# A change to a kernel

A Trainium2 kernel in raw Bass. Each change is traced through the code before it is run; then its result is given, and at the end why.

## The inputs

From the reference program:

~~~python
D_MODEL = 1024
BATCH = 1
SEQ = 1024
DEPTH = 2
DEC_BATCH = 8
DEC_SEQ = 4
PAST_LEN = 1024
PAGE_SIZE = 128
HEAD_DIM = 64
FOX_H = 8
RWKV_H = 4
RET_H = 4
FOX_W = FOX_H * HEAD_DIM
RWKV_W = RWKV_H * HEAD_DIM
RET_W = RET_H * HEAD_DIM
MIX_W = FOX_W + RWKV_W + RET_W
RWKV_LORA_W = 32
RWKV_LORA_A = 32
RWKV_LORA_G = 64
FOX_PROJ = 3 * FOX_W + FOX_H
RWKV_PROJ = 3 * RWKV_W + RWKV_LORA_W + RWKV_LORA_A + RWKV_LORA_G
RET_PROJ = 4 * RET_W
PROJ_W = FOX_PROJ + RWKV_PROJ + RET_PROJ
D_FF = -(-8 * D_MODEL // (3 * 256)) * 256
Q_BLOCK = 128
RET_CHUNK = 128
ROPE_BASE = 10000.0
NORM_EPS = 1e-6
RWKV_GN_EPS = 64e-5
RET_GN_EPS = 1e-5
FORGET_BIAS_LO = 1.0
FORGET_BIAS_HI = 4.0
RWKV_W0_CENTER = -2.0
kernel_name = 'fox_rwkv7_retention_hybrid_step'
F32 = jnp.float32
~~~

The reference program's inputs, by name, type and shape:

~~~text
x_prompt: float32 [1, 1024, 1024]
x_sample: float32 [8, 4, 1024]
cache_fox_k: float32 [2, 80, 128, 8, 64]
cache_fox_v: float32 [2, 80, 128, 8, 64]
cache_fox_logf: float32 [2, 80, 128, 8]
state_rwkv: float32 [2, 8, 4, 64, 64]
state_rwkv_shift: float32 [2, 8, 896]
state_ret: float32 [2, 8, 4, 64, 64]
page_table: int32 [8, 8]
ln_mix_g: float32 [2, 1024]
w_in: float32 [2, 1024, 3464]
fox_qn_g: float32 [2, 64]
fox_kn_g: float32 [2, 64]
fox_f_b: float32 [2, 8]
rwkv_mu: float32 [2, 896]
rwkv_w0: float32 [2, 256]
rwkv_w2: float32 [2, 32, 256]
rwkv_a0: float32 [2, 256]
rwkv_a2: float32 [2, 32, 256]
rwkv_g2: float32 [2, 64, 256]
rwkv_k_k: float32 [2, 256]
rwkv_k_a: float32 [2, 256]
rwkv_r_k: float32 [2, 4, 64]
rwkv_lnx_w: float32 [2, 256]
rwkv_lnx_b: float32 [2, 256]
ret_gn_w: float32 [2, 256]
w_out: float32 [2, 1024, 1024]
ln_ffn_g: float32 [2, 1024]
w_gate: float32 [2, 1024, 2816]
w_up: float32 [2, 1024, 2816]
w_down: float32 [2, 2816, 1024]
~~~

## The kernel

This version passes the check below. Parts that the changes do not touch are left out, as marked.

~~~python
from contextlib import ExitStack
import concourse.bass as bass
from concourse import mybir
F32 = mybir.dt.float32
ALU = mybir.AluOpType
ACT = mybir.ActivationFunctionType
AX = mybir.AxisListType
D = 1024
T = 1024
DEPTH = 2
DB, TS = 8, 4
NPG, PG = 8, 128
HD = 64
FH, RH, EH = 8, 4, 4
FW, RW, EW = FH * HD, RH * HD, EH * HD
RPROJ = 3 * RW + 128
FF = 2816
N_POOL = DB * NPG * 5 // 4
# ... lines 19 to 30 left out
C_R = 3 * FW + FH
# ... lines 32 to 43 left out
for _name, _w in (("ident", P), ("blk", P), ("rot", P),
# ... lines 45 to 47 left out
                  ("s_sel", 2 * P), ("s_req", 2 * DB), ("s_fmask", TS), ("s_tok", 4 * TS), ("s_head", FH),
# ... lines 49 to 79 left out
def build(nc, I, O, decay_rows):
    ctx = ExitStack()
    with ctx:
        def sb(name, shape):
            return ctx.enter_context(nc.sbuf_tensor(name, shape, F32))
        def sem(name):
            return ctx.enter_context(nc.semaphore(name))
# ... lines 87 to 103 left out
        ptab = ctx.enter_context(nc.sbuf_tensor("ptab", [1, DB * NPG], mybir.dt.int32))
# ... lines 105 to 217 left out
        FB = 16384
        fz = region((sil, 0), NT)[0:FH]
        fe = region((sil, NT), NT)[0:FH]
        ncr = region((sil, 0), T)[0:FH]
        lft = region((big, FB + 840), (NTT + 1) * FH)
# ... lines 223 to 237 left out
        NP = NPG * PG
        HPG = NPG // 2
# ... lines 240 to 254 left out
        lfp = region((big, FB + 912), NPG, DB * FH)
        assert FB + 912 + NPG * DB * FH <= mixB0 - NT
# ... lines 257 to 264 left out
        pts = hT[:, 4, 0:NPG * PG].rearrange("p (j r) -> p j r", j=NPG)
# ... lines 266 to 275 left out
        scomb[1].append(sx_last)
        silu = sil[:, :].rearrange("p (c i t) -> p c i t", c=2, i=4)
        xkeep = nc.dram_tensor("x_kept", (KT, P, NT), F32, kind="Internal").ap()
        def left(u):
            a, b = ring[:, 2 * u, :, :], ring[:, 2 * u + 1, :, :]
            s1, s2, s4 = scomb[u]
            return {"P1": a[:, 0:4, :], "P2": a[:, 4:8, :], "P3": s4, "P4": b[:, 4:8, :], "P5": s1, "P6": s2, "P7": b[:, 0:4, :]}
        def right(c):
            lo, hi = slice(TP * c, TP * c + TP), slice(NH + TP * c, NH + TP * c + TP)
            return {"P1": hT[:, 0:4, lo], "P2": hT[:, 4:8, lo], "P3": hT[:, 4:8, hi], "P4": tcomb[:, 2, :, lo],
                    "P5": hT[:, 0:4, hi], "P6": tcomb[:, 1, :, lo], "P7": tcomb[:, 0, :, lo]}
        nsq = region((sil, 0), 2, NT)
        nrs = hT[:, 7, 0:TP]
        xstage = region((big, 0), NTT + 1, D)
        xsq = [region((sil, NT * i), KT, P) for i in range(2)]
        ytile = region((big, 2 * D), KT, P)
        yrows = region((big, 3 * D), 2, D)
        consts_in = sem("consts_in")
        x_in = [sem(f"x_in{t}") for t in range(NTT + 1)]
        x_sq, x_sum = sem("x_squared"), sem("x_summed")
        params_in, cols_ready = sem("params_in"), sem("vectors_ready")
        cols_in = [sem("vectors_in0"), sem("vectors_in1")]
        loaded = [sem(f"loaded{i}") for i in range(RING)]
        down_loaded = [sem(f"down_loaded{i}") for i in range(2)]
        gemm_done = sem("gemm_done")
        evac = [sem("evac0"), sem("evac1")]
        xt_pe, xt_ev = sem("xt_pe"), sem("xt_ev")
        n_pe, n_dve, n_act = sem("norm_pe"), sem("norm_dve"), sem("norm_act")
        out_done = sem("out_done")
        zero_done = sem("zero_done")
        shift_in, shift_out = sem("shift_in"), sem("shift_out")
        pr_dve, pr_act, pr_pe = sem("prep_dve"), sem("prep_act"), sem("prep_pe")
        rw_dve, rw_act, rw_pe, rw_pool = sem("rwkv_dve"), sem("rwkv_act"), sem("rwkv_pe"), sem("rwkv_pool")
        rm_dve = sem("rwkv_masked")
        rn_dve, rn_act, rn_pe, rn_pool = (sem(f"rwkv_out_{x}") for x in ("dve", "act", "pe", "pool"))
        rp_dve, rp_act, rp_pe, rv_act = sem("operands_dve"), sem("operands_act"), sem("operands_pe"), sem("operands_tok")
        rs_dve, rs_act, rs_pe, rs_in, rs_out = (sem(f"rsample_{x}") for x in ("dve", "act", "pe", "in", "out"))
        re_in, re_out, re_dve, re_act, re_pe = (sem(f"ret_{x}") for x in ("in", "out", "dve", "act", "pe"))
        rt_dve, rt_act, rt_pe, rt_pool = (sem(f"retchunk_{x}") for x in ("dve", "act", "pe", "pool"))
        rq_dve, rq_pe, ret_rows, ret_rows_out = sem("retscores_dve"), sem("retscores_pe"), sem("ret_rows"), sem("ret_rows_out")
        fn_dve, fn_act, fn_pe = (sem(f"foxnorm_{x}") for x in ("dve", "act", "pe"))
        fg_dve, fg_act, fg_pe = (sem(f"gate_{x}") for x in ("dve", "act", "pe"))
        fp_dve, fp_act, fp_pe, fp_pool = (sem(f"foxprompt_{x}") for x in ("dve", "act", "pe", "pool"))
        fp_ncb = [sem(f"decay_rows_in{u}") for u in range(4)]
        ko_free = sem("fox_k_stored")
        fs_dve, fs_pe = sem("foxsample_dve"), sem("foxsample_pe")
# ... lines 322 to 328 stand in the diff
        table_in, lft_out = sem("table_in"), sem("log_gates_out")
        ro_pe, ro_act, ro_out = sem("rstate_pe"), sem("rstate_act"), sem("rstate_out")
        one_done = sem("one_done")
# ... lines 332 to 338 stand in the diff
            return evac[j % 2], l * HALF + j // 2 + 2
        def job_psum(j):
            s = 3 * (j % 2)
            return ps[:, s:s + 3, 0:TB]
        def job_psum_tm(j):
            s = 3 * (j % 2)
            return ps[:, s:s + 3, :].rearrange("p a (b c) -> p (a b) c", c=P)
        NRM_DVE = Steps(*names("sq", KT), *names("h", KT))
        NRM_PE = Steps(*names("sum", KT), "rows")
        NRM_ACT = Steps("ln", "rstd")
        ROW = (6, 2, 3, 0, 1, 4, 5)
        CHUNKS = ((0, 360), (360, 720), (720, XW))
        PR_DVE = Steps("zero", "cum0", "st0", "kac", "diff6", "xs6", "diff2", "xs2", "kk0", "ksq0", "diff3", "xs3", "kk1", "ksq1",
                       "kmul0", "k2_0", "diff0", "xs0", *names("kmax", 2, 3), "kmul1", "k2_1", "diff1", "xs1",
                       "kkn0", "bv0", "kkn1", "bv1", "diff4", "xs4", "diff5", "xs5")
        PR_ACT = Steps("tanh", "sg", *names("w0", 3), *names("a0", 3), *names("w1", 3), *names("a1", 3), "ln0", "rn0", "ln1", "rn1")
        PR_PE = Steps(*names("w0", 3), *names("a0", 3), *names("w1", 3), *names("a1", 3), *names("ss", 2, 3))
        RW_POOL = Steps("vs", "sg")
        RP_DVE = Steps("cum0", "cum1", "kp", "kn", "B", "K", "rk2", "A", "R", "dend", "sm0", "sm1")
        RP_ACT = Steps("e0", "e1", "pi0", "pi1", "fm")
        RP_PE = Steps("Lab", "L", "Lk", "tr")
        RM_DVE = Steps("DT", "Lrb", "D", "Z1", "N", "Lak", "Lrk")
        RW_DVE = Steps("Z2", "D8", "Z3", "Z4", "QT", "Y0", "Q2T", "Y1", "Y2", "X0a", "X0b", "s0", "sf0", "sf1")
        RW_ACT = Steps("D2", "D2T", "D4", "D4T", "g", "Q", "M", "Q2", "Q4", "TT", "U", "Y")
        RN_DVE = Steps(*names("bn", 4), *names("ag", 4), *names("yn", 4), "yw", "yb", "yg")
        RN_ACT = Steps("ln", "rstd", "ro")
        RN_PE = Steps("ro")
        RN_POOL = Steps("bv", "bb")
        RV_ACT = Steps("vbk", "bon")
        RW_PE = Steps("D2", "D2T", "D4", "D4T", "Z2", "D8", "Z3", "g", "Z4", "Q", "QT", "M",
                      "Q2", "Q2T", "Q4", "Y1", "Y2", "X0", "TT", "U", "Y", "dS")
        RS_DVE = Steps("zero", "cum0", "cum1", "cum2", "cum3", "A0", "A1", "R", "B", "K", "rk2", "vs", "sg", "aex", "rex", "sts",
                       "D", "DT", "Z1", "Lrb", "Lak", "Lrk", "Z2", "X0", *names("uex", 4), *names("vex", 4), "s0", "sf",
                       *names("bn", 4), *names("ag", 4), *names("yn", 4), "yw", "yb", *names("bo", 4), "yg")
        RS_ACT = Steps("e5", "pi5", "vbk", "bon", "D2", "U", "ln", "rstd", "ro", "nat")
        RS_PE = Steps("st", "L", "tr", "D2", "Z2", "g", "X0", "U", "Y", "dS", "ro", "nat")
        NORM4 = (*names("bn", 4), *names("ag", 4), *names("yn", 4), "yw", "yg")
        RE_DVE = Steps("R", *[f"{a}{i}" for i in range(4) for a in ("xc", "ts", "add")],
                       "xcs0", "xcs1", "tss0", "tss1", "adds", "qd", "qex", *names("vex", 4), "st", "kd", "R0", "R1", *NORM4)
        RE_PE = Steps(*names("rot", 4), "rots", "kt", "O", "dR", "ro")
        RE_ACT = Steps("ln", "rstd", "ro")
        RT_POOL = Steps("qd")
        RQ_PE = Steps("kt")
        RQ_DVE = Steps("st", "kd")
        RT_DVE = Steps("R0", "R1", *NORM4, first=3)
# ... lines 384 to 432 left out
        w_in = I["w_in"]
        @block.sync
        def _(sp):
            def w_block(l, w, c, kt=KT):
                return w[bass.ds(l, 1), :, bass.ds(c, P)].rearrange("a (k p) c -> p (a k) c", p=P)
            def load(l, j, src):
                sp.dma_start(ring[:, j % RING, :, :], src).then_inc(loaded[j % RING], 16)
            def free(l, j):
                sp.wait_ge(gemm_done, l * PJOBS + j - RING + 1)
                sp.sem_inc(passed, 1)
            for t in range(0, NTT, 2):
                sp.dma_start(xstage[:, t, :], I["x_prompt"][0, P * t:P * t + P, :]).then_inc(x_in[t], 16)
            sp.dma_start(xstage[0:NS, NTT, :], I["x_sample"].rearrange("b t d -> (b t) d")).then_inc(x_in[NTT], 16)
            RFC = [C_R + P * m for m in ROW] + [C_FL]
            load(0, 0, w_block(0, w_in, RFC[0]))
            vecs = (("ln_mix", "ln_mix_g", 8), ("ln_ffn", "ln_ffn_g", 8), ("mu", "rwkv_mu", 7), ("w0", "rwkv_w0", 2),
                    ("a0", "rwkv_a0", 2), ("kk", "rwkv_k_k", 2), ("ka", "rwkv_k_a", 2))
            sp.wait_ge(one_done, 3)
            def parameters(i):
                with nc.allow_non_contiguous_dma("short parameter vectors"):
                    for name, src, n in vecs:
                        c = COLS[name][0]
                        sp.dma_start(cols_all[:, i, c:c + n], I[src][i, :].rearrange("(m p) -> p m", p=P)).then_inc(cols_in[i], 16)
                    for h in range(RH):
                        r = slice(HD * (h % 2), HD * (h % 2) + HD)
                        sp.dma_start(cols_all[r, i, COLS["rk"][0] + h:COLS["rk"][0] + h + 1], I["rwkv_r_k"][i, h, :].unsqueeze(1)).then_inc(cols_in[i], 16)
                    for name, src in (("qn", "fox_qn_g"), ("kn", "fox_kn_g")):
                        for k in range(2):
                            sp.dma_start(cols_all[HD * k:HD * k + HD, i, COLS[name][0]:COLS[name][0] + 1], I[src][i, :].unsqueeze(1)).then_inc(cols_in[i], 16)
                    sp.dma_start(cols_all[0:FH, i, COLS["fb"][0]:COLS["fb"][0] + 1], I["fox_f_b"][i, :].unsqueeze(1)).then_inc(cols_in[i], 16)
            parameters(0)
            for j in range(1, RING):
                load(0, j, w_block(0, w_in, RFC[j]))
            parameters(1)
            with sp.Fori(0, DEPTH) as l:
                for j in range(RING, 8):
                    free(l, j)
                    load(l, j, w_block(l, w_in, RFC[j]))
                for j0, c0_, n in ((J_FQ, C_FQ, 4), (J_EQ, C_EQ, 4), (J_EV, C_EV, 4), (J_FK, C_FK, 4), (J_FV, C_FV, 4)):
                    for j in range(j0, j0 + n):
                        free(l, j)
                        load(l, j, w_block(l, w_in, c0_ + P * (j - j0)))
                sp.wait_ge(table_in, 16)
                sp.wait_ge(re_act, RE_ACT.at(l, "ro"))
                sp.sem_inc(passed, 1)
                def half(n_, seqs):
                    g, a, keys = n_ // 4, n_ % 2, n_ % 4 < 2
                    kind, done = ("cache_fox_k", key_in) if keys else ("cache_fox_v", value_in)
                    for b in seqs:
                        for j in range(0, HPG, 2):
# ... lines 483 to 488 stand in the diff
                half(2, range(1))
                sp.wait_ge(fp_dve, FP_DVE.at(l, "1o"))
                sp.wait_ge(fg_dve, FG_DVE.at(l, "vn"))
                sp.wait_ge(fp_pool, FP_POOL.at(l, "v3"))
                sp.wait_ge(fox_out, l * 16 + 16)
                sp.wait_ge(fox_out2, l * 16 + 16)
# ... lines 495 to 500 stand in the diff
                sp.wait_ge(fp_dve, FP_DVE.at(l, "3o"))
                sp.wait_ge(lft_out, l * 32 + 32)
                sp.wait_ge(ko_out, l * 80 + 80)
                sp.sem_inc(passed, 1)
                half(1, range(2, 4))
                half(2, range(3, 4))
                for n_, it, done in ((3, 2 * l, "T33"), (4, 2 * l, "T73"), (5, 2 * l, "V0"), (6, 2 * l, "V1"), (7, 2 * l + 1, "T33")):
                    sp.wait_ge(fgr_pe, G_PE.at(it, done))
                    sp.sem_inc(passed, 1)
                    half(n_, range(4))
                for j in range(J_OUT, J_OUT + RING):
                    if j == J_OUT + RING - 1:
                        sp.wait_ge(fgr_pe, G_PE.at(l * 2 + 1, "V0"))
                    sp.sem_inc(passed, 1)
                    free(l, j)
                    load(l, j, w_block(l, I["w_out"], P * (j - J_OUT)))
                for j in range(J_OUT + RING, J_FF):
                    free(l, j)
                    load(l, j, w_block(l, I["w_out"], P * (j - J_OUT)))
                def pair(q, u):
                    load(l, u, w_block(l, I["w_gate" if u < 2 else "w_up"], q * (2 * P) + P * (u % 2)))
                for u in range(RING):
                    sp.wait_ge(gemm_done, l * PJOBS + (J_FF + u - RING + 1))
                    pair(0, u)
                with sp.Fori(1, PAIRS) as q:
                    for u in range(RING):
                        sp.wait_ge(ff_pe, FF_PE.at(l * PAIRS + q - 1, f"{'gguu'[u]}1P4"))
                        pair(q, u)
                for j in range(2):
                    if j == 0:
                        sp.wait_ge(gemm_done, l * PJOBS + J_OUT + 1)
                    else:
                        sp.wait_ge(ff_pe, FF_PE.at(l * PAIRS + PAIRS - 1, "u1P4"))
                    sp.dma_start(wd[:, j, :, :], w_block(l, I["w_down"], P * j)).then_inc(down_loaded[j], 16)
                for j in range(2, KT):
                    sp.wait_ge(gemm_done, l * PJOBS + J_DOWN + j - 2 + 1)
                    sp.dma_start(wd[:, j % 2, :, :], w_block(l, I["w_down"], P * j)).then_inc(down_loaded[j % 2], 16)
                for j in range(RING):
                    sp.wait_ge(ff_pe, FF_PE.at(l * PAIRS + PAIRS - 1, f"{'gguu'[j]}1P4"))
                    sp.sem_inc(passed, 1)
                    load(0, j, w_block(DEPTH - 1 - l, w_in, RFC[j]))
            for s in range(RING):
                sp.wait_ge(loaded[s], 16 * (DEPTH * JOBS // RING + 1))
        @block.gpsimd
        def _(pool):
            cst = I["consts"]
# ... lines 547 to 551 left out
            for t in range(1, NTT, 2):
                pool.dma_start(xstage[:, t, :], I["x_prompt"][0, P * t:P * t + P, :]).then_inc(x_in[t], 16)
            for c, name, w in ((0, "s_sel", 2 * P), (256, "s_req", 2 * DB), (272, "s_fmask", 28)):
                pool.dma_start(scon[:, c:c + w], cst[:, CONSTS[name][0]:CONSTS[name][0] + w]).then_inc(sample_const, 16)
            pool.dma_start(ptab[:, :], I["page_table"].rearrange("b j -> (b j)").unsqueeze(0)).then_inc(table_in, 16)
            pool.wait_ge(consts_in, 2 * 16)
            pool.tensor_scalar(identb[:, :], ident[:, :], 1.0, None, ALU.mult).then_inc(ident_shortened, 1)
            with pool.Fori(0, DEPTH) as l:
                pool.wait_ge(evac[0], l * HALF + 1)
                pool.wait_ge(evac[1], l * HALF + 1)
                for r0, src, n in ((0, "rwkv_w2", 32), (32, "rwkv_a2", 32), (64, "rwkv_g2", 64)):
                    pool.dma_start(lora[r0:r0 + n, :], I[src][bass.ds(l, 1), :, :].rearrange("a k c -> k (a c)")).then_inc(params_in, 16)
                for k, src in enumerate(("rwkv_lnx_w", "rwkv_lnx_b", "ret_gn_w")):
                    pool.dma_start(rows[:, k, :], I[src][bass.ds(l, 1), :].to_broadcast((P, RW))).then_inc(params_in, 16)
                pool.dma_start(region((wdf, WM), 5 * P), cst[:, CONSTS["m_d"][0]:CONSTS["m_d"][0] + 5 * P]).then_inc(params_in, 16)
                pool.dma_start(region((wdf, SM_), 392), cst[:, CONSTS["s_l"][0]:CONSTS["s_l"][0] + 392]).then_inc(params_in, 16)
                with nc.allow_non_contiguous_dma("feature-major rows"):
                    for m in range(7):
                        pool.dma_start(shin[:, m, :], I["state_rwkv_shift"][bass.ds(l, 1), :, P * m:P * m + P].rearrange("a b p -> p (a b)")).then_inc(shift_in, 16)
# ... lines 571 to 577 left out
                    pool.dma_start(O["rwkv_shift_prompt"][bass.ds(l, 1), 0, :].rearrange("a (m p) -> p (a m)", p=P), shout[:, :, 0]).then_inc(shift_out, 16)
                    for m in range(7):
                        pool.dma_start(O["rwkv_shift_sample"][bass.ds(l, 1), :, P * m:P * m + P].rearrange("a b p -> p (a b)"),
# ... lines 581 to 607 left out
                pool.sem_inc(passed, 1)
                pool.dma_start(nat[0:HD].rearrange("v b (h k) -> v (b h) k", h=RH),
                               I["state_rwkv"][bass.ds(l, 1)].rearrange("a b h v k -> v (a b h) k")).then_inc(rs_in, 16)
                pool.wait_ge(ro_act, l + 1)
                pool.sem_inc(passed, 1)
                pool.dma_start(O["rwkv_state_prompt"][bass.ds(l, 1), 0].rearrange("a h v k -> v (a h) k"),
                               sl[9][0:HD, 0:2, :].rearrange("v m (h k) -> v (m h) k", h=2)).then_inc(ro_out, 16)
                pool.wait_ge(rs_act, RS_ACT.at(l, "nat"))
                pool.sem_inc(passed, 1)
                pool.dma_start(O["rwkv_state_sample"][bass.ds(l, 1)].rearrange("a b h v k -> v (a b h) k"),
                               nat_out[0:HD].rearrange("v b (h k) -> v (b h) k", h=RH)).then_inc(rs_out, 16)
                pool.wait_ge(rs_dve, RS_DVE.at(l, "vex3"))
                pool.sem_inc(passed, 1)
                for dst, name, w in ((rconst, "cross", 2886), (region((big, RS0), 198), "s_dmask", 198), (rot, "rot", P)):
                    pool.dma_start(dst, cst[:, CONSTS[name][0]:CONSTS[name][0] + w]).then_inc(re_in, 16)
                for m in range(2):
                    pool.dma_start(rss[:, m, :, :], I["state_ret"][bass.ds(l, 1), :, 2 * m:2 * m + 2].rearrange("a b h d e -> (h d) (a b) e")).then_inc(re_in, 16)
                for c in range(NTT):
                    RT_POOL.start()
                    pool.wait_ge(rq_pe, RQ_PE.at(l * NTT + c, "kt"))
                    q = eqk[:, 0:2, P * c:P * c + P]
                    RT_POOL.mark(pool.tensor_tensor(q, q, cross, ALU.mult), rt_pool, "qd")
                pool.wait_ge(rt_dve, RT_DVE.at(l * NTT + NTT - 1, "R1"))
                pool.sem_inc(passed, 1)
                pool.dma_start(O["ret_state_prompt"][bass.ds(l, 1), 0].rearrange("a (m h) d e -> (h d) (a m) e", m=2), rst).then_inc(re_out, 16)
                pool.wait_ge(re_dve, RE_DVE.at(l, "R1"))
                pool.sem_inc(passed, 1)
                for m in range(2):
                    pool.dma_start(O["ret_state_sample"][bass.ds(l, 1), :, 2 * m:2 * m + 2].rearrange("a b h d e -> (h d) (a b) e"), rss[:, m, :, :]).then_inc(re_out, 16)
                pool.wait_ge(re_dve, RE_DVE.at(l, "yg"))
                pool.wait_ge(re_act, RE_ACT.at(l, "ro"))
                pool.sem_inc(passed, 1)
                pool.wait_ge(table_in, 16)
                pool.dma_start(fmask, cst[:, CONSTS["fmask"][0]:CONSTS["fmask"][0] + P]).then_inc(fox_const, 16)
                pool.dma_start(pick[0:2], cst[0:P:HD, CONSTS["blk"][0]:CONSTS["blk"][0] + P]).then_inc(fox_const, 16)
                pool.wait_ge(fg_dve, FG_DVE.at(l, "cs"))
                pool.sem_inc(passed, 1)
                pool.dma_start(decay_rows, ncr).then_inc(decay_out, 16)
                for b in range(DB):
                    pool.dma_start(lfnew[FH * b:FH * b + FH, :], fl[0:FH, T + TS * b:T + TS * b + TS]).then_inc(past_in, 16)
                pool.wait_ge(fox_const, l * 32 + 32)
                pool.sem_inc(passed, 1)
                pool.tensor_scalar(fmaskb[:, :], fmask, -1.0, None, ALU.mult).then_inc(mask_turned, 1)
                def decay_row_pair(u):
                    pool.dma_start(ncb[u], decay_rows[2 * u:2 * u + 2, :].unsqueeze(0).to_broadcast((P, 2, T))).then_inc(fp_ncb[u], 16)
                pool.wait_ge(decay_out, l * 16 + 16)
# ... lines 654 to 663 stand in the diff
                pool.dma_start(O["fox_v_prompt"][bass.ds(l, 1)].rearrange("a n p h d -> p (a n) (h d)"), fv[:, 0:NTT, :]).then_inc(fox_out, 16)
                pool.dma_start(O["fox_v_sample"][bass.ds(l, 1)].rearrange("a b t h d -> (a b t) (h d)"), fv[0:NS, NTT, :]).then_inc(fox_out2, 16)
                decay_row_pair(2)
                FP_POOL.start()
                for u in range(2, 4):
                    FP_POOL.mark(pool.tensor_copy(vp[u], fv[:, 0:NTT, P * u:P * u + P]), fp_pool, f"v{u}")
                pool.wait_ge(fg_act, FG_ACT.at(l, "lft"))
                pool.sem_inc(passed, 1)
                lf3 = lft.rearrange("p (n h) -> p n h", h=FH)
                pool.dma_start(O["fox_logf_prompt"][bass.ds(l, 1)].rearrange("a n p h -> p (a n) h"), lf3[:, 0:NTT, :]).then_inc(lft_out, 16)
                pool.dma_start(O["fox_logf_sample"][bass.ds(l, 1)].rearrange("a b t h -> (a b t) h"), lf3[0:NS, NTT, :]).then_inc(lft_out, 16)
                def half(n_, seqs):
                    g, a, keys = n_ // 4, n_ % 2, n_ % 4 < 2
                    kind, done = ("cache_fox_k", key_in) if keys else ("cache_fox_v", value_in)
                    for b in seqs:
                        for j in range(1, HPG, 2):
                            n = pool.value_load(ptab[0:1, bass.ds(g * (4 * NPG) + (b * NPG + a * HPG + j), 1)], min_val=0, max_val=N_POOL - 1)
                            pool.dma_start(page_at(n_, b, j), I[kind][bass.ds(l, 1), bass.ds(n, 1)].rearrange("a n p h d -> p (a n h d)")).then_inc(done[a][1], 16)
                pool.wait_ge(fg_act, FG_ACT.at(l, "kos"))
                pool.sem_inc(passed, 1)
                pool.dma_start(O["fox_k_sample"][bass.ds(l, 1)].rearrange("a b t h d -> (a b t) (h d)"), kos[0:NS]).then_inc(ko_out, 16)
                half(0, range(1, 4))
                for p in range(4):
                    pool.wait_ge(fp_act, FP_ACT.at(l, f"{p}ko"))
                    pool.sem_inc(passed, 1)
                    pool.dma_start(O["fox_k_prompt"][bass.ds(l, 1), :, :, 2 * p:2 * p + 2, :].rearrange("a n p h d -> p (a n) (h d)"), ko).then_inc(ko_out, 16)
                    pool.wait_ge(ko_out, l * 80 + (p * 16 + 32))
                    pool.sem_inc(ko_free, 1)
                    pool.wait_ge(fp_dve, FP_DVE.at(l, f"{p}o"))
                    pool.sem_inc(passed, 1)
                    if p == 0:
                        half(0, range(1))
                    if p == 1:
                        decay_row_pair(3)
                        pool.wait_ge(fg_dve, FG_DVE.at(l, "vn"))
                        pool.wait_ge(fp_pool, FP_POOL.at(l, "v3"))
                        pool.wait_ge(fox_out, l * 16 + 16)
                        pool.wait_ge(fox_out2, l * 16 + 16)
                        pool.sem_inc(passed, 1)
                        half(1, range(2))
                    if p < 3:
                        half(2, range(p, p + 1))
                pool.wait_ge(fp_dve, FP_DVE.at(l, "3o"))
                pool.wait_ge(lft_out, l * 32 + 32)
                pool.wait_ge(ko_out, l * 80 + 80)
                pool.sem_inc(passed, 1)
# ... lines 710 to 739 left out
            with pool.Fori(0, NTT // 2) as t:
                for u in range(2):
                    pool.wait_ge(y_ev, t * 2 + u + 1)
                    pool.dma_start(O["y_prompt"][0, bass.ds((t * 2 + u) * P, P), :], yrows[:, u, :]).then_inc(y_out[u], 16)
# ... lines 744 to 748 left out
        def _(pe):
# ... lines 750 to 837 left out
            with pe.Fori(0, DEPTH) as l:
# ... lines 839 to 1241 left out
                for i in range(NTT + 1):
                    n = P if i < NTT else NS
                    last = tr(ps[0:n, 7, FH * i:FH * i + FH], fl[0:FH, P * i:P * i + n])
# ... lines 1245 to 1288 left out
                                acts.append(copied)
                        pe.wait_ge(*fa(max(acts, key=FP_ACT.names.index)))
                        for k in range(4 * c, min(4 * c + 4, i + 1)):
                            last = tr(ps[:, 4 + x % 2, P * (k % 4):P * (k % 4) + P], sp_[i % 2][:, hh, sp_at(i) + P * k:sp_at(i) + P * k + P])
                        FP_PE.mark(last, fp_pe, f"{u}pt{i}{hh}{c}")
                def values(u, i):
                    if i == 0:
                        if u:
                            pe.wait_ge(*fd(f"{u - 1}o"))
                        else:
                            pe.wait_ge(fg_act, FG_ACT.at(l, "kos"))
                        if u >= 2:
                            pe.wait_ge(fp_pool, FP_POOL.at(l, f"v{u}"))
                        pe.sem_inc(passed, 1)
                    pe.wait_ge(*fa(f"{u}{piece_names(i, 0)[-1]}"))
                    pe.wait_ge(*fd(f"{u}{piece_names(i, 1)[-1]}"))
                    for k in range(i + 1):
                        for hh in range(2):
                            r = slice(HD * hh, HD * hh + HD)
                            last = mm(ps[r, 6 + i // 4, P * (i % 4):P * (i % 4) + P], vp[u][:, k, r], ptt[:, hh, k, :], k == 0, k == i)
                    FP_PE.mark(last, fp_pe, f"{u}V{i}")
                scores(0, 0)
                scores(0, 1)
                for u in PAIRS_Q:
                    if u:
                        pe.wait_ge(*fa(f"{u - 1}R"))
                    for i in range(NTT):
                        last = tr(ps[:, 4 + i // 4, P * (i % 4):P * (i % 4) + P], fqk[:, 4 + u, P * i:P * i + P])
                    FP_PE.mark(last, fp_pe, f"{u}ko")
                    for i in QB:
                        if ahead(i):
                            scores(u, ahead(i))
                        if i:
                            values(u, i - 1)
                        probs(u, i)
                    if u < 3:
                        scores(u + 1, 0)
                        scores(u + 1, 1)
                    pe.wait_ge(*fd(f"{u}r"))
                    pe.wait_ge(*fa(f"{u}{piece_names(NTT - 1, 0)[-1]}"))
                    for k in range(NTT):
                        last = tr(ps[0:2, 4 + k // 4, P * (k % 4):P * (k % 4) + P], rrec[:, 2 * k:2 * k + 2])
                    FP_PE.mark(last, fp_pe, f"{u}rt")
                    values(u, NTT - 1)
                    pe.wait_ge(*fd(f"{u}rt"))
                    for a in range(2):
# ... lines 1335 to 1341 stand in the diff
                    last = tr(ps[0:DB * FH, j // 4, P * (j % 4):P * (j % 4) + P], lfp[:, j, :])
                last.then_inc(fs_pe, 1)
                for g in range(2):
                    it = l * 2 + g
                    G_PE.start()
                    gd = lambda n: (fgr_dve, G_DVE.at(it, n))
                    ga = lambda n: (fgr_act, G_ACT.at(it, n))
                    ev = lambda u, b: (gd if b % 2 else ga)(f"kt{u}{b}")
                    pe.wait_ge(*gd("creq"))
                    R64 = slice(0, DB * FH)
                    for a in range(2):
                        mm(ps[:, a, :], cur_sel[R64, :], ncs[R64, 512 * a:512 * a + 512], True, False)
                    last = mm(ps[:, 2, 0:TS], cur_sel[R64, :], ncs[R64, NP:NP + TS], True, False)
                    G_PE.mark(last, fgr_pe, "bias")
                    def key_tr(u):
                        a, p = u // 4, u % 4
                        if p == 0:
                            for s in key_in[a]:
                                pe.wait_ge(s, it * PAGES_IN + PAGES_IN)
                        for b in range(4):
                            if u:
                                pe.wait_ge(*ev(u - 1, b))
                            for j in range(HPG):
                                last = tr(ps[:, 3 + b, P * j:P * j + P], page_at(4 * g + a, b, j)[:, P * p:P * p + P])
                            G_PE.mark(last, fgr_pe, f"T{u}{b}")
                    def key_scores(u):
                        a, p = u // 4, u % 4
                        pe.wait_ge(*ev(u, 2))
                        pe.wait_ge(*ev(u, 3))
                        if a == 0:
                            for b in range(4):
                                mm(ps[NS * b:NS * b + NS, 2, 0:TS], cur_q[:, b, p, :], cur_k[:, p, TS * b:TS * b + TS], False, p == 3)
                        for b in range(4):
                            last = mm(ps[NS * b:NS * b + NS, a, :], cur_q[:, b, p, :], keyt(u, b), False, p == 3)
                        G_PE.mark(last, fgr_pe, f"S{u}")
                    for u in UNITS:
                        key_tr(u)
                        if u:
                            key_scores(u - 1)
                    key_scores(UNITS[-1])
                    pe.wait_ge(*gd("pn"))
                    for c in range(2):
                        for j in range(4 * c, 4 * c + 4):
                            last = tr(ps[:, 3 + c, P * (j % 4):P * (j % 4) + P], pss[:, P * j:P * j + P])
                        G_PE.mark(last, fgr_pe, f"P{c}")
                    pe.wait_ge(*gd("pne"))
# ... lines 1388 to 1446 left out
                with pe.Fori(1, PAIRS) as q:
# ... lines 1448 to 1466 left out
            with pe.Fori(1, NTT // 2) as t:
# ... lines 1468 to 1476 left out
        def _(v):
            def on(*waits):
                for s, val in waits:
                    v.wait_ge(s, val)
# ... lines 1481 to 1529 left out
            with v.Fori(0, DEPTH) as l:
                v.wait_ge(cols_in[0], 16 * NCOLS_IN)
                v.wait_ge(cols_in[1], l * (16 * NCOLS_IN) + 1)
                v.tensor_copy(cols[:, :].unsqueeze(1), cols_all[:, bass.ds(l, 1), :]).then_inc(cols_ready, 1)
# ... lines 1534 to 1891 left out
                fr = slice(0, FH)
# ... lines 1893 to 1917 left out
                fgm(v.tensor_tensor_scan(ncr, ones[fr, 0:1].to_broadcast((FH, T)), fl[fr, 0:T], 0.0, ALU.mult, ALU.add), "cs")
# ... lines 1919 to 1937 left out
                fm = lambda ins, n: FP_DVE.mark(ins, fp_dve, n)
                fa = lambda n: (fp_act, FP_ACT.at(l, n))
                fpp = lambda n: (fp_pe, FP_PE.at(l, n))
                def lowest(u, i):
                    if i == 0:
                        on((fp_ncb[u], l * 16 + 16))
                    w = P * (i + 1)
                    on(fpp(f"{u}S{i}"))
                    v.sem_inc(passed, 1)
                    for hh in range(2):
                        b0 = 2 * hh + (i % 2 if i < 4 else 0)
                        fm(v.tensor_tensor_reduce(sp_[i % 2][:, hh, sp_at(i):sp_at(i) + w], ps[:, b0:b0 + 1 + i // 4, :].rearrange("p a b -> p (a b)")[:, 0:w],
                                                  ncb[u][:, hh, 0:w], 1.0, 3.0e38, ALU.add, ALU.min, mn[:, 2 * i + hh:2 * i + hh + 1]), f"{u}d{i}{hh}")
                def turned(u, i):
                    for n, (hh, c) in enumerate(pieces(i)):
                        if (first_piece(i) + n) % 2:
                            on(fpp(f"{u}pt{i}{hh}{c}"))
                            e = min(4 * c + 4, i + 1)
                            fm(v.tensor_copy(ptt[:, hh, 4 * c:e, :], ps[:, 5, 0:P * (e - 4 * c)].rearrange("p (b c) -> p b c", c=P)), f"{u}pt{i}{hh}{c}")
                lowest(0, 0)
                lowest(0, 1)
                for u in PAIRS_Q:
                    for i in QB:
                        if ahead(i):
                            lowest(u, ahead(i))
                        turned(u, i)
                    on(fa(f"{u}e{NTT - 1}1"))
                    fm(v.reciprocal(rrec, rsum), f"{u}r")
                    if u < 3:
                        lowest(u + 1, 0)
                    on(fpp(f"{u}rt"))
                    fm(v.tensor_copy(rrow, ps[0:2, 4:6, :].rearrange("p a b -> p (a b)")), f"{u}rt")
                    if u < 3:
                        lowest(u + 1, 1)
                    on(fa(f"{u}R"))
                    v.sem_inc(passed, 1)
                    fm(v.tensor_tensor(hT[:, u, 0:T], ps[:, 6:8, :].rearrange("p a b -> p (a b)"), rbc, ALU.mult), f"{u}o")
                fsm_ = lambda ins, n: FS_DVE.mark(ins, fs_dve, n)
                fsd = lambda n: (fs_dve, FS_DVE.at(l, n))
                FS_DVE.start()
                on((fp_dve, FP_DVE.at(l, "3o")))
                fsm_(v.memset(qb, 0.0), "qz")
                on(fsd("qz"))
                for p in range(4):
                    for k in range(2):
                        r = slice(HD * k, HD * k + HD)
                        c = 8 * p + 4 * k
                        fsm_(v.tensor_copy(qb[r, :, p, c:c + TS], qn[r, p, :].rearrange("p (b t) -> p b t", t=TS)), f"q{p}{k}")
                R64 = slice(0, DB * FH)
                on((fs_pe, l + 1), (past_in, l * NPAST + NPAST))
                fsm_(v.tensor_copy(lfs[R64, 0:NP], ps[R64, 0:2, :].rearrange("p a b -> p (a b)")), "lfs")
                fsm_(v.tensor_copy(lfs[R64, NP:NP + TS], lfnew[R64, :]), "lfn")
                on(fsd("lfn"))
                fsm_(v.tensor_tensor_scan(ncs[R64], ones[R64, 0:1].to_broadcast((DB * FH, NP + TS)), lfs[R64], 0.0, ALU.mult, ALU.subtract), "ncs")
                on(fsd("ncs"), (sample_const, 3 * 16))
                v.sem_inc(passed, 1)
                with v.Fori(0, 2) as g:
                    it = l * 2 + g
                    G_DVE.start()
                    gm = lambda ins, n: G_DVE.mark(ins, fgr_dve, n)
                    gd = lambda n: (fgr_dve, G_DVE.at(it, n))
                    ga = lambda n: (fgr_act, G_ACT.at(it, n))
                    gp = lambda n: (fgr_pe, G_PE.at(it, n))
                    gm(v.tensor_copy(cur_q, qb[:, bass.ds(g * 4, 4), :, :]), "cq")
                    gm(v.tensor_copy(cur_k, kn[:, :, bass.ds(g * 16, 16)]), "ck")
                    gm(v.tensor_copy(cur_sel[R64], ssel[R64, bass.ds(g, 1), :].rearrange("p a b -> p (a b)")), "csel")
                    gm(v.tensor_copy(cur_req, sreq[:, bass.ds(g, 1), :].rearrange("p a b -> p (a b)")), "creq")
                    for u in UNITS:
                        for b in (1, 3):
                            on(gp(f"T{u}{b}"))
                            gm(v.tensor_copy(keyt(u, b), ps[:, 3 + b, :]), f"kt{u}{b}")
                    on(gp(f"S{UNITS[-1]}"))
                    past = ps[:, 0:2, :].rearrange("p a b -> p (a b)")
                    gm(v.tensor_tensor(smn, ps[:, 2, 0:TS], sfm, ALU.add), "sn")
                    gm(v.tensor_reduce(fsm[:, 0:1], past, AX.X, ALU.max), "mx")
                    on(gd("sn"))
                    gm(v.tensor_reduce(fsm[:, 1:2], smn, AX.X, ALU.max), "mn")
                    on(gd("mn"))
                    gm(v.tensor_tensor(fsm[:, 2:3], fsm[:, 0:1], fsm[:, 1:2], ALU.max), "max")
                    on(gd("max"))
                    gm(v.tensor_scalar(fsm[:, 3:4], fsm[:, 2:3], -1.0, None, ALU.mult), "neg")
                    on(ga("en"))
                    gm(v.tensor_tensor(fsm[:, 6:7], fsm[:, 4:5], fsm[:, 5:6], ALU.add), "sum")
                    on(gd("sum"))
                    gm(v.reciprocal(fsm[:, 7:8], fsm[:, 6:7]), "rec")
                    on(gd("rec"))
                    gm(v.tensor_scalar(pss, pss, fsm[:, 7:8], None, ALU.mult), "pn")
                    on(gd("pn"))
                    gm(v.tensor_tensor(pn, pss[:, NP:NP + TS].unsqueeze(1).to_broadcast((P, DB, TS)), cur_req.unsqueeze(2).to_broadcast((P, DB, TS)), ALU.mult), "pne")
                    on(gp("P1"))
                    gm(v.tensor_copy(pts[:, 4:8, :], ps[:, 4, :].rearrange("p (j r) -> p j r", j=4)), "pt1")
                    on(gp("Pn"))
                    gm(v.tensor_copy(pnt[SR], ps[SR, 5, 0:P]), "pnt")
                    on(gp("V1"))
                    gm(v.tensor_tensor(om.rearrange("p (h d) -> p h d", h=FH), ps[:, 7, :].rearrange("p (h d) -> p h d", h=FH),
                                       shead.unsqueeze(2).to_broadcast((P, FH, HD)), ALU.mult), "om")
                    on(gp("F"))
                    gm(v.tensor_copy(hT[:, 0:4, bass.ds(g * 16 + T, 16)], ps[:, 5, 0:64].rearrange("p (m c) -> p m c", m=4)), "o")
                on((fgr_dve, G_DVE.at(l * 2 + 1, "o")), (fox_out2, l * 16 + 16), (lft_out, l * 32 + 32))
# ... lines 2037 to 2080 left out
                def pair_of_tiles(q, last=False):
# ... lines 2082 to 2088 left out
                    tile = lambda f, n, c: big[:, bass.ds((q * 2 + f) * NT + (NH * n + TP * c), TP)]
# ... lines 2090 to 2123 left out
                with v.Fori(0, PAIRS - 1) as q:
# ... lines 2125 to 2137 left out
            with v.Fori(1, NTT) as t:
                v.wait_ge(y_pe, t)
                v.tensor_copy(ytile, xT[:, :, bass.ds(t * P, P)]).then_inc(y_st, 1)
# ... lines 2141 to 2143 left out
        def _(a):
            def on(*waits):
                for s, val in waits:
                    a.wait_ge(s, val)
# ... lines 2148 to 2167 left out
            with a.Fori(0, DEPTH) as l:
# ... lines 2169 to 2187 left out
                def gate(m, s, c):
                    n = f"{'wa'[s]}{m}{c}"
                    x, e = CHUNKS[c]
                    dst, b0 = ((sw, "w0"), (bv, "a0"))[s]
                    on((pr_pe, PR_PE.at(l, n)))
                    mark(act(dst[:, m, x:e], ps[:, 6 + (6 * m + 3 * s + c) % 2, 0:e - x], ACT.Sigmoid, bias=col(b0, m)), pr_act, n)
# ... lines 2194 to 2365 left out
                fga(a.copy(lft, ps[:, 7, 0:(NTT + 1) * FH]), "lft")
# ... lines 2367 to 2406 left out
                with a.Fori(0, 2) as g:
# ... lines 2408 to 2441 left out
                with a.Fori(1, PAIRS) as q:
# ... lines 2443 to 2448 left out
            with a.Fori(1, NTT // 2) as t:
# ... lines 2450 to 2455 left out
_INS = ['x_prompt', 'x_sample', 'cache_fox_k', 'cache_fox_v', 'cache_fox_logf', 'state_rwkv', 'state_rwkv_shift',
# ... lines 2457 to 2460 left out
_OUTS = [("y_prompt", (1, T, D)), ("y_sample", (DB, TS, D)),
         ("fox_k_prompt", (DEPTH, _NP, PG, FH, HD)), ("fox_v_prompt", (DEPTH, _NP, PG, FH, HD)),
         ("fox_logf_prompt", (DEPTH, _NP, PG, FH)),
         ("rwkv_state_prompt", (DEPTH, 1, RH, HD, HD)), ("rwkv_shift_prompt", (DEPTH, 1, RPROJ)),
         ("ret_state_prompt", (DEPTH, 1, EH, HD, HD)),
         ("fox_k_sample", (DEPTH, DB, TS, FH, HD)), ("fox_v_sample", (DEPTH, DB, TS, FH, HD)),
         ("fox_logf_sample", (DEPTH, DB, TS, FH)),
         ("rwkv_state_sample", (DEPTH, DB, RH, HD, HD)), ("rwkv_shift_sample", (DEPTH, DB, RPROJ)),
         ("ret_state_sample", (DEPTH, DB, EH, HD, HD))]
def shape_constants(np):
# ... lines 2471 to 2508 left out
    pos = np.concatenate([np.arange(T), NPG * PG + np.arange(NS) % TS]).astype(np.float32)
# ... lines 2510 to 2514 left out
    put("s_sel", ((np.arange(64)[:, None, None] // FH == 4 * g[None, :, None] + r[None, None, :] // 32)
         & (np.arange(64)[:, None, None] % FH == r[None, None, :] % 32 // TS)))
# ... lines 2517 to 2519 left out
    put("s_head", np.arange(FH)[None, :] == r[:, None] % 32 // TS)
    return c
def kernel(**inputs):
# ... lines 2523 to 2534 left out
    build(nc, ins, outs, nc.dram_tensor("decay_rows", (FH, T), F32, kind="Internal").ap())
    r = run_bass_kernel_spmd(nc, [arrays], core_ids=[0])
    return tuple(r.results[0][f"out_{name}"] for name, _ in _OUTS)
~~~

## The check

Each version is built for the chip and then run in the instruction-level simulator with its race detector on. The run must end, and the outputs must be finite and agree with the reference within bounds. A version can fail by a data race, a semaphore race, a deadlock, NaN or inf, wrong values, a read of memory that it has not written, or a refusal by the build. The simulator fills memory that was never written with NaN and refuses most reads of bytes that still belong to an earlier tile.

## Change 1, to the kernel above

~~~diff
--- before.py
+++ after.py
@@ -322,7 +322,7 @@
         fgr_dve, fgr_act, fgr_pe = (sem(f"foxgroup_{x}") for x in ("dve", "act", "pe"))
         mask_turned, ident_shortened = sem("fox_mask_turned"), sem("ident_shortened")
         fox_const, fox_out, fox_out2, ko_out = sem("fox_const"), sem("fox_v_out"), sem("fox_v_sample_out"), sem("fox_k_out")
-        decay_out, past_in = sem("decay_rows_out"), sem("past_gates_in")
+        decay_out, past_in, past_paged = sem("decay_rows_out"), sem("last_gates_in"), sem("past_gates_in")
         key_in = [[sem(f"keys_in{i}_{e}") for e in ("sp", "pool")] for i in range(2)]
         value_in = [[sem(f"values_in{i}_{e}") for e in ("sp", "pool")] for i in range(2)]
         sample_const = sem("sample_consts_in")
@@ -332,7 +332,7 @@
         passed = sem("passed")
         y_st, y_pe, y_ev, y_out = sem("y_st"), sem("y_pe"), sem("y_ev"), [sem("y_out0"), sem("y_out1")]
         HALF = PJOBS // 2
-        NPAST = (NPG + 1) * DB * 16
+        NPAST = NPG * DB * 16
         NPARAM = 8
         NCOLS_IN = 16
         def evac_at(l, j):
@@ -483,6 +483,12 @@
                             n = sp.value_load(ptab[0:1, bass.ds(g * (4 * NPG) + (b * NPG + a * HPG + j), 1)], min_val=0, max_val=N_POOL - 1)
                             sp.dma_start(page_at(n_, b, j), I[kind][bass.ds(l, 1), bass.ds(n, 1)].rearrange("a n p h d -> p (a n h d)")).then_inc(done[a][0], 16)
                 half(0, range(1, 4))
+                def past_gates(b0, b1):
+                    with sp.Fori(b0, b1) as b:
+                        for j in range(NPG):
+                            page = sp.value_load(ptab[0:1, bass.ds(b * NPG + j, 1)], min_val=0, max_val=N_POOL - 1)
+                            sp.dma_start(lfp[:, j, bass.ds(b * FH, FH)], I["cache_fox_logf"][bass.ds(l, 1), bass.ds(page, 1)].rearrange("a n p h -> p (a n h)")).then_inc(past_paged, 16)
+                past_gates(0, DB // 2)
                 sp.wait_ge(fp_dve, FP_DVE.at(l, "0o"))
                 sp.sem_inc(passed, 1)
                 half(0, range(1))
@@ -495,6 +501,7 @@
                 sp.sem_inc(passed, 1)
                 half(1, range(2))
                 half(2, range(1, 2))
+                past_gates(DB // 2, DB)
                 sp.wait_ge(fp_dve, FP_DVE.at(l, "2o"))
                 sp.sem_inc(passed, 1)
                 half(2, range(2, 3))
@@ -654,10 +661,6 @@
                 pool.sem_inc(passed, 1)
                 decay_row_pair(0)
                 decay_row_pair(1)
-                with pool.Fori(0, DB) as b:
-                    for j in range(NPG):
-                        page = pool.value_load(ptab[0:1, bass.ds(b * NPG + j, 1)], min_val=0, max_val=N_POOL - 1)
-                        pool.dma_start(lfp[:, j, bass.ds(b * FH, FH)], I["cache_fox_logf"][bass.ds(l, 1), bass.ds(page, 1)].rearrange("a n p h -> p (a n h)")).then_inc(past_in, 16)
                 pool.wait_ge(*evac_at(l, J_OUT - 2))
                 pool.wait_ge(*evac_at(l, J_OUT - 1))
                 pool.sem_inc(passed, 1)
@@ -1335,7 +1338,8 @@
                         last = mm(ps[:, 4 + a, :], pick[0:2, :], rrow[:, 512 * a:512 * a + 512])
                     FP_PE.mark(last, fp_pe, f"{u}R")
                 pe.wait_ge(fp_dve, FP_DVE.at(l, "3o"))
-                pe.wait_ge(past_in, l * NPAST + NPAST)
+                pe.wait_ge(past_paged, l * NPAST + NPAST)
+                pe.wait_ge(past_in, l * (DB * 16) + DB * 16)
                 pe.wait_ge(sample_const, 3 * 16)
                 pe.sem_inc(passed, 1)
                 for j in range(NPG):
~~~

### Trace

1. The diff, hunk by hunk.
   - Hunk 1 adds a semaphore `past_paged`, named "past_gates_in", and renames the string of `past_in` to "last_gates_in".
   - Hunk 2 changes `NPAST` from `(NPG + 1) * DB * 16` to `NPG * DB * 16`.
   - Hunk 3 adds `past_gates(b0, b1)` on the SP queue and calls it for sequences 0 to 3. It reads `ptab`, writes `lfp`, and increments `past_paged`.
   - Hunk 4 calls it on SP for sequences 4 to 7, after `half(2, range(1, 2))`.
   - Hunk 5 removes the Pool loop that loaded `lfp` and incremented `past_in`.
   - Hunk 6 replaces PE's single wait on `past_in` with a wait on `past_paged` and a wait on `past_in` at `l * (DB * 16) + DB * 16`.

2. Semaphore names. The handles are distinct and the strings are distinct: "last_gates_in" and "past_gates_in". The old string now belongs to the new handle, which is harmless because waits go by handle. One more semaphore is used out of the 256 that the Trainium skill's overview gives per NeuronCore, of which some are reserved. The total cannot be formed from the printed lines, and the growth is one.

3. The constants. `NPG` = 8 and `DB` = 8. The old `NPAST` is 9 * 8 * 16 = 1152 and the new one is 8 * 8 * 16 = 1024. In the passing code, one layer gives `past_in` 8 increments of 16 from `lfnew` (128) and 64 increments of 16 from the page loop (1024). The sum is 1152, so the two printed sources account for the old constant exactly, and no omitted source adds to it.

4. The new producer of `past_paged`. `past_gates(0, DB // 2)` runs b = 0, 1, 2, 3 with j = 0 to 7, which is 32 DMAs and 512 counts. `past_gates(DB // 2, DB)` runs b = 4 to 7, again 512. One layer gives 1024, so layer 0 ends at 1024 and layer 1 at 2048. PE waits for `l * NPAST + NPAST`, which is 1024 and then 2048. Each is the full count of everything issued up to that layer, so it cannot be met while one of those DMAs is still outstanding. This closes.

5. Indices of the new DMAs. At b = 0, j = 0 the table entry is 0 and the columns are `lfp[:, 0, 0:8]`. At b = 4, j = 3 the entry is 35 and the columns are `lfp[:, 3, 32:40]`. At b = 7, j = 7 the entry is 63 and the columns are `lfp[:, 7, 56:64]`. `ptab` has 64 entries and `lfp` has `DB * FH` = 64 columns per j, so all are inside. Source and destination are both F32 and there is no cast, which the Trainium skill's DMA page would restrict to GpSimd. Source and destination each run over 128 partitions of 8 contiguous elements, far below the HWDGE descriptor limit. The operands are legal on SP.

6. Is `ptab` present when SP reads it? SP runs `sp.wait_ge(table_in, 16)` earlier in the layer, and the only printed increment is the `ptab` load of 16. That closes the read.

7. Are the bytes of `lfp` free when SP writes them? The region is `(big, FB + 912)` with 512 elements, directly after `lft`, whose 72 elements start at `FB + 840`. `lft` ends at `FB + 912`, so the two do not overlap. Pool used to start this write after waiting for `fg_dve` "cs", `fox_const` and `decay_out`. SP now starts the first half after `re_act` "ro", `table_in` and the issue of `half(0, range(1, 4))`, without the "cs" wait. Whether some gate step still uses those bytes of `big` lies in omitted lines, so this stays open and carries no finding.

8. Reuse across layers. PE reads `lfp` in its eight transposes before `last.then_inc(fs_pe, 1)`. SP writes `lfp` again in layer 1 only after passing layer 0's late waits, such as `fgr_pe` for `G_PE.at(it, done)` and the feed-forward waits. PE marks those group steps after the transposes in its program, and the Trainium skill's TensorE page says matmuls complete in program order. The reuse is ordered.

9. PE's wait on `past_in`. It now asks for 128 at l = 0 and 256 at l = 1. The `lfnew` loop on Pool issues 8 DMAs of 16 per layer, giving 128 and 256. PE passes this wait.

10. The removed block and the waits that go with it. `past_in` lost 1024 counts per layer. PE's wait was changed. Is there another consumer? The Vector block has this line, outside every hunk: `on((fs_pe, l + 1), (past_in, l * NPAST + NPAST))`. It stands before `fsm_(v.tensor_copy(lfs[R64, 0:NP], ...), "lfs")`.

11. That wait with real values. At l = 0 it asks `past_in >= 0 * 1024 + 1024` = 1024. The remaining source is the `lfnew` loop: 16 after the first DMA, 64 after the fourth, 128 after the eighth. Even if Pool could reach layer 1, `past_in` would end at 256. The new `NPAST` lowers the threshold by only 128, while the supply falls by 1024. So the wait has no increment that can meet it.

12. Does anything else release it? Step 3 showed that the old constant equals the two printed sources. One was deleted and its counts now go to `past_paged`, a different semaphore. No printed line redirects them to `past_in`, and `then_inc(past_paged, 16)` touches that handle only.

13. The consequence for the other engines. The Vector queue stops before "lfs", so `ncs` is never scanned and the `v.Fori(0, 2)` loop never marks "creq". PE passes its own waits, finishes the `lfp` transposes, increments `fs_pe`, and stops at `pe.wait_ge(*gd("creq"))`. SP then waits for `fgr_pe` at "T33", which PE never marks. The kernel cannot end.

14. Remaining place: Pool after the removal. After `decay_row_pair(1)` it goes on to `pool.wait_ge(*evac_at(l, J_OUT - 2))` and the V output stores. Neither depends on the removed loop, so nothing is lost there. SP's second call stands after the `fp_dve` "1o" wait, and PE needs `past_paged` only after "3o". SP's waits up to "2o" do not depend on that PE wait, so no separate cycle arises.

15. Weighing. The certain fault is the unchanged Vector wait: it asks for 1024 of a semaphore that layer 0 raises to 128, on every schedule. The possible fault is the earlier start of the `lfp` write against users of `big` in omitted lines. It would come sooner in the layer, but no printed line shows a conflict. The forecast is a deadlock with Vector held at `past_in` in layer 0.

Verdict before the run: it deadlocks (chance of passing: 2 in 100).

### Result

The version deadlocked.

~~~text
DeadlockException: Deadlock detected!
simulate(): machine quiescent with 20 timeline(s) still parked — deadlock:
  Core 0: PE waits for DVE, DVE waits for PL, PL waits for PE.
  The program has branches, so an instruction said to be still to come may never run.
  Core 0: PE is stuck at I-9154 (Matmult, kernel.py:754): foxgroup_dve (Sem185) is 0 and must be >= 4. DVE I-14078 (TensorCopy, kernel.py:2005) would add 1, but comes 9 instructions after I-14062, where DVE is stuck; 32 more instructions would add to it.
  Core 0: DVE is stuck at I-14062 (TensorCopy, kernel.py:1992): last_gates_in (Sem195) is 128 and must be >= 1024. PL I-2577 (DMACopy, kernel.py:654) adds 16 on each pass of its loop, and PL is stuck in that loop at I-3102; 7 more instructions would add to it.
  Core 0: PL is stuck 
~~~

## Trying a fix

Steps 10 to 13 found this. DVE's stop at `last_gates_in`, 128 against 1024, is its unchanged `past_in` wait; PE's `foxgroup_dve` wait follows. PL's line is cut. The wait needs the eight `lfnew` loads' count, as PE's has; `fs_pe` already carries PE's `past_paged` wait.

~~~diff
--- before.py
+++ after.py
@@ -1989,5 +1989,5 @@
                         fsm_(v.tensor_copy(qb[r, :, p, c:c + TS], qn[r, p, :].rearrange("p (b t) -> p b t", t=TS)), f"q{p}{k}")
                 R64 = slice(0, DB * FH)
-                on((fs_pe, l + 1), (past_in, l * NPAST + NPAST))
+                on((fs_pe, l + 1), (past_in, l * (DB * 16) + DB * 16))
                 fsm_(v.tensor_copy(lfs[R64, 0:NP], ps[R64, 0:2, :].rearrange("p a b -> p (a b)")), "lfs")
                 fsm_(v.tensor_copy(lfs[R64, NP:NP + TS], lfnew[R64, :]), "lfn")
~~~

DVE now waits for 128 and then 256, the full supply of the `lfnew` loads through each layer, so `ncs` and "creq" can follow. The pages stay ordered through PE and `fs_pe`. What the deadlock may have hidden is SP's earlier write of `lfp`, without the "cs" wait, against a left-out user of `big`. The run got past that place in layer 0 with no race reported, which makes a pass likely. Chance of passing: 85 in 100.

The patched version passed the check.

The run confirms that Vector's `past_in` wait was the only fault the check meets; the patched version was not run on a chip. The patch cures it: the wait asks for the full `lfnew` supply, and page order still comes through PE and `fs_pe`. It gives up no overlap and no part of the change. SP's earlier `lfp` write against left-out users of `big` passed in the simulator only, and no printed line asks for another mend.

## Why change 1 failed

The rule comes from the code and is arithmetic: a wait must not ask for more than its increments can supply. Before the change, Pool's page loop supplied the counts that Vector's wait asked for beyond the `lfnew` loads. On a chip this wait would hang too (not run): the Trainium skill's page on debugging hangs lists unsatisfiable semaphore waits as a cause.

The trace in hindsight. Steps 10 and 11 decided it and hold, and step 13's stop of PE at "creq" fits the reported need for 4, since "creq" is the fourth mark. Step 7 left open, because of left-out lines, whether the earlier `lfp` write meets another user of `big`. The patched version keeps that SP placement and the simulator reported no race in it; that settles the doubt for the check but not for a chip.

To carry over. When some DMAs move from one semaphore to a new one, find every wait on the old semaphore on every engine, also outside the diff, and recompute its threshold from the increments that remain, especially where a shared constant was only partly reduced.
